# A change to a kernel

A Trainium2 kernel in raw Bass. Each change is traced through the code before it is run; then its result is given, and at the end why.

## The inputs

From the reference program:

~~~python
D_MODEL = 1024
BATCH = 1
SEQ = 1024
DEPTH = 1
DEC_BATCH = 8
DEC_SEQ = 4
PAST_LEN = 256
PAGE_SIZE = 128
HEAD_DIM = 64
N_HEADS = D_MODEL // HEAD_DIM
H_A = N_HEADS // 2
H_B = N_HEADS - H_A
KVH_B = 2
GROUP_B = H_B // KVH_B
IDX_HEADS = 8
IDX_DIM = 64
PATTERNS = ((128, 1), (512, 4), (2048, 16))
MAX_WINDOW = 2048
BAND = 128
TOPK_MAX = 256
QBLOCK = 128
ROPE_THETA = 500000.0
ROPE_DIM = HEAD_DIM // 4
D_FF = -(-8 * D_MODEL // (3 * 256)) * 256
EPS = 1e-6
PROJ_SIZES = (H_A * HEAD_DIM, H_A * HEAD_DIM, H_A * HEAD_DIM,
              H_B * HEAD_DIM, KVH_B * HEAD_DIM, KVH_B * HEAD_DIM,
              IDX_HEADS * IDX_DIM, IDX_DIM, IDX_HEADS)
PROJ_WIDTH = sum(PROJ_SIZES)
kernel_name = "hybrid_dilated_dsa_decoder_step"
_drawn_inputs = setup_inputs
def setup_inputs(seed: int = 0) -> dict:
    key = jax.random.key(seed)
    ks = jax.random.split(key, 24)
    f32 = jnp.float32
    n_pages = PAST_LEN // PAGE_SIZE
    n_pool = (5 * DEC_BATCH * n_pages + 3) // 4
    win_buf = min(MAX_WINDOW, PAST_LEN)
    nrm = lambda k, shape, scale=1.0: jax.random.normal(k, shape, f32) * scale
    gain = lambda k, shape: 1.0 + 0.02 * jax.random.normal(k, shape, f32)
    perm = jax.random.permutation(ks[8], n_pool)
    page_table = perm[:DEC_BATCH * n_pages].reshape(DEC_BATCH, n_pages).astype(jnp.int32)
    return {
        "x_prompt": nrm(ks[0], (BATCH, SEQ, D_MODEL)),
        "x_sample": nrm(ks[1], (DEC_BATCH, DEC_SEQ, D_MODEL)),
        "state_win_k": nrm(ks[2], (DEPTH, DEC_BATCH, win_buf, H_A, HEAD_DIM)),
        "state_win_v": nrm(ks[3], (DEPTH, DEC_BATCH, win_buf, H_A, HEAD_DIM)),
        "cache_k": nrm(ks[4], (DEPTH, n_pool, PAGE_SIZE, KVH_B, HEAD_DIM)),
        "cache_v": nrm(ks[5], (DEPTH, n_pool, PAGE_SIZE, KVH_B, HEAD_DIM)),
        "cache_idx_k": nrm(ks[6], (DEPTH, n_pool, PAGE_SIZE, IDX_DIM)),
        "page_table": page_table,
        "c_prompt": nrm(ks[7], (BATCH, D_MODEL)),
        "c_sample": nrm(ks[9], (DEC_BATCH, D_MODEL)),
        "w_ada": nrm(ks[10], (DEPTH, D_MODEL, 6 * D_MODEL), 0.5 * D_MODEL ** -0.5),
        "b_ada": nrm(ks[11], (DEPTH, 6 * D_MODEL), 0.02),
        "norm1_g": gain(ks[12], (DEPTH, D_MODEL)),
        "w_in": nrm(ks[13], (DEPTH, D_MODEL, PROJ_WIDTH), D_MODEL ** -0.5),
        "q_norm_a": gain(ks[14], (DEPTH, HEAD_DIM)),
        "k_norm_a": gain(ks[15], (DEPTH, HEAD_DIM)),
        "q_norm_b": gain(ks[16], (DEPTH, HEAD_DIM)),
        "k_norm_b": gain(ks[17], (DEPTH, HEAD_DIM)),
        "w_out": nrm(ks[18], (DEPTH, D_MODEL, D_MODEL), D_MODEL ** -0.5),
        "norm2_g": gain(ks[19], (DEPTH, D_MODEL)),
        "w_gate_up": nrm(ks[20], (DEPTH, D_MODEL, 2 * D_FF), D_MODEL ** -0.5),
        "w_down": nrm(ks[21], (DEPTH, D_FF, D_MODEL), D_FF ** -0.5),
    }
def setup_inputs(seed=0):
    import zlib
    import numpy as np
    out = dict(_drawn_inputs(seed))
    spreads = {}
    factors = {'norm1_g': 2.882,
     'q_norm_a': 8.0,
     'k_norm_a': 3.037,
     'q_norm_b': 8.0,
     'k_norm_b': 2.856,
     'norm2_g': 8.0}
    for name, (base, spread) in spreads.items():
        noise = np.random.default_rng([zlib.crc32(name.encode()), seed]).standard_normal(out[name].shape)
        drawn = base * np.exp(spread * noise) if base else spread * noise
        out[name] = __import__('jax').numpy.asarray(drawn.astype(out[name].dtype))
    for name, factor in factors.items():
        out[name] = (out[name] * factor).astype(out[name].dtype)
    return out
~~~

## The kernel

This version passes the check below. Parts that the changes do not touch are left out, as marked.

~~~python
from contextlib import ExitStack
import numpy as np
import concourse.bass as bass
from concourse import mybir
F32 = mybir.dt.float32
F32R = mybir.dt.float32r
BF16 = mybir.dt.bfloat16
U32 = mybir.dt.uint32
U8 = mybir.dt.uint8
I32 = mybir.dt.int32
ALU = mybir.AluOpType
ACT = mybir.ActivationFunctionType
AX = mybir.AxisListType
P = 128
D = 1024
KD = D // P
SEQ = 1024
# ... lines 18 to 20 left out
TOK = SEQ + NSAMP
THIRD = TOK // 3
NTILE = SEQ // P
HD = 64
# ... lines 25 to 32 left out
WCH = 256
# ... lines 34 to 36 left out
PERS_END = 20480
XB = 25344
def constants():
# ... lines 40 to 42 left out
    col = np.arange(1024)[None, :]
# ... lines 44 to 97 left out
    def at(self, name, shape, dt, off):
        size = int(np.prod(shape[1:])) * {F32: 4, F32R: 4, BF16: 2, U32: 4, U8: 1, I32: 4}[dt]
        self.end = off + (size + 31) // 32 * 32
        assert self.end <= self.size, (name, self.end)
        return self.nc.alloc_sbuf_tensor_at(name, list(shape), dt, offset=self.base + off)
def build(nc, A):
    T = Tensors(nc)
    ctx = ExitStack()
    with ctx:
        def sem(name):
            return ctx.enter_context(nc.semaphore(name))
        bank = [ctx.enter_context(nc.psum_tensor(f"bank{b}", [P, 512], F32)) for b in range(4)]
        wide = [ctx.enter_context(nc.psum_tensor(f"wide{b}", [P, 1024], F32)) for b in range(2)]
        ident = T.at("ident", [P, P], F32, 0)
# ... lines 112 to 120 left out
        S = dict(T=T, sem=sem, bank=bank, wide=wide, ident=ident, causal=causal, ones=ones, modT=modT,
# ... lines 122 to 127 left out
def first_head(T, S):
    sem = S["sem"]
    RAW = XB + 8 * KD * 1152
    SLOT0 = RAW + 12 * KD * WCH
    qn = [T.at("qn0", [P, NTILE, P], F32, RAW)]
    kn = [T.at("kn0", [P, NTILE, P], F32, T.end)]
# ... lines 134 to 136 left out
    mask_a = T.at("mask_a", [P, 1024], F32, T.end)
# ... lines 138 to 141 left out
    S.update(qn=qn, kn=kn, qst=qst, kst=kst, lst=lst, mask_a=mask_a, qS=qS, kH=kH, kL=kL)
    S.update(mask_in=sem("mask_in"), q_in=[sem(f"q_in{r}") for r in range(2)],
             kv_in=[sem(f"kv_in{r}") for r in range(2)], q_hi=sem("q_hi"), q_lo=sem("q_lo"), k_hi=sem("k_hi"),
             k_lo=sem("k_lo"), filled=sem("filled"), act_out=sem("act_out"), dve_out=sem("dve_out"))
def front(nc, A, S):
    T, sem, bank, wide = S["T"], S["sem"], S["bank"], S["wide"]
    ident, causal, ones, modT, vecT = S["ident"], S["causal"], S["ones"], S["modT"], S["vecT"]
# ... lines 149 to 173 left out
    pages = T.at("pages", [1, 16], I32, T.end)
# ... lines 175 to 183 left out
    raw = T.at("raw", [P, 3, KD, WCH], F32, T.end)
    WB = T.end
    whi = T.at("whi", [P, 2, KD, WCH], F32R, WB)
    wlo = T.at("wlo", [P, 2, KD, WCH], F32R, T.end)
    UB = T.end
# ... lines 189 to 191 left out
    LB = T.end
# ... lines 193 to 201 left out
    assert T.end <= WB
    iqn = T.at("iqn", [P, NTILE + 1, 512], F32, LB)
    ikH = T.at("ikH", [P, SEQ], F32R, T.end)
    ikL = T.at("ikL", [P, SEQ], F32R, T.end)
# ... lines 206 to 208 left out
    sco = T.at("sco", [P, sum(width)], F32, T.end)
    relu = T.at("relu", [P, 2, 1024], F32, WB)
# ... lines 211 to 218 stand in the diff
    ikTs = T.at("ikTs", [HD, NSEQ, PAST], F32, S["pers"] - 36 * P * 2)
    ikNew = T.at("ikNew", [HD, NSAMP], F32, T.end)
    assert T.end <= S["pers"]
    sig = T.at("sig", [P, sum(width)], F32, LB)
    junk = T.at("junk", [P, sum(width)], U8, LB + 18432)
    selG = T.at("selG", [P, 1024], F32, LB + 18432)
    selE = T.at("selE", [P, 1024], F32, T.end)
    assert T.end <= LB + 18432 + 8192
    tally = T.at("tally", [P, 896 + 1024], BF16, LB + 18432 + 4352)
# ... lines 228 to 238 left out
    CH = [("iq", IQ, 256), ("iq", IQ + 256, 256), ("ik", PROJ - P, P)]
    LATE = [("qa", QA, 256), ("qa", QA + 256, 256), ("ka", KA, 256), ("ka", KA + 256, 256), ("va", VA, 256),
            ("va", VA + 256, 256), ("qb", QB, 256), ("qb", QB + 256, 256), ("kv", KB, 256)]
    ada_at = 2 * D // WCH
    adas = [("ada", a * WCH, WCH) for a in range(6 * D // WCH)]
    order = adas[:ada_at] + CH
# ... lines 245 to 250 left out
    proj = [c for c in order if c[0] != "ada"]
    ada_no, proj_no = {}, {}
    for n, c in enumerate(order):
        (ada_no if c[0] == "ada" else proj_no)[n] = len(ada_no if c[0] == "ada" else proj_no)
    units = [(c, t) for c in range(len(proj)) for t in range(NTILE + 1)]
    NIDX = 3 * (NTILE + 1)
    ada_bank = [(bank[0], bank[1]) if a < ada_at else (bank[2 + a % 2], wide[1][:, 512 * (a % 2):512 * (a % 2) + 512])
                for a in range(len(adas))]
    late_bank = [bank[0], bank[1], wide[0][:, 0:512], wide[0][:, 512:1024]]
    def unit_bank(u):
        return bank[u % 2] if u < NIDX else late_bank[(u - NIDX) % 4]
    START = ["x0", "x1", "x2", "small", "x3", "x4", "ada0", "x5", "x6", "ada1", "x7", "x8", "ada2", "rs", "ada3",
             "ada4", "pages0", "ada5", "ada6", "pages1", "ada7"]
# ... lines 264 to 269 stand in the diff
    def normed(u):
        return kind(u) in ("qa", "ka", "qb", "kv")
    def roped(u):
        return normed(u) or kind(u) in ("iq", "ik")
    def heads(u):
        return {"kv": 2, "ik": 1}.get(kind(u), 4)
# ... lines 276 to 278 left out
    def stores(u):
        c, t = units[u]
        kd, col, _ = proj[c]
# ... lines 282 to 284 left out
        if kd in ("qa", "qb"):
            base = col - QA if kd == "qa" else 512 + col - QB
            r = [(A["scr_q"][tok, base:base + 256], 0, 256)]
        elif kd in ("ka", "va"):
# ... lines 289 to 305 left out
    nst = [0] * len(units)
# ... lines 307 to 309 left out
        nst[u] = tot[u % 4]
# ... lines 311 to 313 left out
    raw_in = [sem(f"raw_in{r}") for r in range(3)]
# ... lines 315 to 325 left out
    ada_mm = sem("ada_mm")
# ... lines 327 to 337 left out
    whi_done = sem("whi_done")
    wlo_done = sem("wlo_done")
# ... lines 340 to 347 left out
    unit_st = [sem(f"unit_st{r}") for r in range(4)]
# ... lines 349 to 382 left out
    with nc.Block() as block:
        @block.sync
        def _(sp):
# ... lines 386 to 393 left out
            sp.dma_start(ident[:], A["ident"]).then_inc(x_in[0], 16)
# ... lines 395 to 398 left out
            def load(n):
                kd, col, w = order[n]
                if n >= 3:
                    m = n - 3
                    if m in ada_no:
                        sp.wait_ge(ada_mm, ada_no[m] + 1)
                    else:
                        sp.wait_ge(whi_done, proj_no[m] + 1)
                        sp.wait_ge(wlo_done, proj_no[m] + 1)
                elif n == 2:
                    sp.wait_ge(small_t, 9)
                src = A["w_ada" if kd == "ada" else "w_in"][0, :, col:col + w].rearrange("(k p) n -> p k n", p=P)
                sp.dma_start(raw[:, n % 3, :, 0:w], src).then_inc(raw_in[n % 3], 16)
            def store(u):
# ... lines 413 to 418 left out
                for s in stores(u):
                    if len(s) == 4:
                        n = s[3]
                        src = ubuf[n * TSEQ:(n + 1) * TSEQ, u % 4, s[1]:s[2]]
# ... lines 423 to 439 stand in the diff
                load_x(t)
            first = ada_at + 3
            for n in range(2, first + 3):
                load(n)
                if n == ada_at + 1:
                    sp.wait_ge(x_lowT, NTILE + 1)
                    sp.wait_ge(x_highT, NTILE + 1)
# ... lines 447 to 462 stand in the diff
        def _(pe):
            def small():
                pe.wait_ge(consts_in, NCONST)
                pe.wait_ge(c_silu, 1)
                for k in range(KD):
                    pe.transpose(bank[0][:, k * 9:k * 9 + 9], crow[0:9, k * P:(k + 1) * P],
                                 ident[0:9, 0:9]).then_inc(small_t, 1)
                pe.transpose(bank[1][:, 0:64], vrow[:], ident[0:64, 0:64]).then_inc(small_t, 1)
# ... lines 471 to 491 left out
            def ada(n):
                a = ada_no[n]
                pe.wait_ge(small_e, 1)
                pe.wait_ge(raw_in[n % 3], 16 * (n // 3 + 1))
# ... lines 496 to 503 left out
                mm.then_inc(ada_mm, 1)
# ... lines 505 to 514 left out
            def project(n, turns=()):
# ... lines 516 to 518 left out
                pe.wait_ge(whi_done, c + 1)
                pe.wait_ge(wlo_done, c + 1)
# ... lines 521 to 529 left out
                for t in range(NTILE + 1):
# ... lines 531 to 534 left out
                    if t == 0:
                        pe.wait_ge(ada_nat, ada_at)
                        pe.wait_ge(ada_done, ada_at)
                    if u >= NIDX + 4:
                        pe.wait_ge(unit_read, u - 3)
                    elif u >= NIDX:
                        pe.wait_ge(unit_read, NIDX)
                    elif u >= 2:
                        pe.wait_ge(unit_read, u - 1)
                    if order[n][0] == "ik":
                        rows = P if t < NTILE else NSAMP
                        pe.wait_ge(ikf_out, min(2, (t * P + rows - 1) // THIRD) + 1)
                        pe.transpose(bank[u % 2][0:rows, 0:P], ikF[:, t * P:t * P + rows], ident[:]).then_inc(unit_mm, 1)
# ... lines 548 to 574 left out
            def indexer():
                pe.wait_ge(ada_done, ada_at)
# ... lines 577 to 620 left out
            def sample_indexer():
# ... lines 622 to 629 left out
                pe.transpose(bank[2][0:HD, 256:288], ikn[0:NSAMP, NTILE, :],
                             ident[0:NSAMP, 0:NSAMP]).then_inc(sx_tr, 1)
# ... lines 632 to 680 left out
            for x in range(6):
# ... lines 682 to 686 left out
                if x >= 2:
                    pe.wait_ge(S["dve_out"] if x % 2 else S["act_out"], x // 2)
# ... lines 689 to 691 left out
                mm.then_inc(S["filled"], 1)
        @block.scalar
        def _(act):
# ... lines 695 to 704 left out
            def ada_evac(a):
                act.wait_ge(ada_mm, a + 1)
# ... lines 707 to 715 left out
            def split_w(n):
                c = proj_no[n]
                w = order[n][2]
                act.wait_ge(raw_in[n % 3], 16 * (n // 3 + 1))
                if c >= 2:
                    act.wait_ge(unit_mm, (c - 1) * (NTILE + 1))
                if c == 3:
                    act.wait_ge(tr_fill, 4)
                if c == 4:
                    act.wait_ge(ix_acc, 48)
                act.activation(whi[:, c % 2, :, 0:w], raw[:, n % 3, :, 0:w], ACT.Copy).then_inc(whi_done, 1)
# ... lines 727 to 731 left out
            def unit(u):
                c, t = units[u]
                kd, col, w = proj[c]
                src = unit_bank(u)
                act.wait_ge(unit_mm, u + 1)
                if kd == "iq":
                    act.activation(iqn[:, t, col - IQ:col - IQ + 256], src[:, 0:256], ACT.Copy).then_inc(unit_read, 1)
# ... lines 739 to 744 left out
                else:
                    if u - NIDX >= 4:
                        act.wait_ge(unit_st[u % 4], 16 * nst[u - 4])
# ... lines 748 to 771 left out
            for th in range(3):
                cols = slice(th * THIRD, min((th + 1) * THIRD, SEQ))
                if th == 2:
                    act.wait_ge(scaled_x, 3)
                    act.activation(xhi[:, :, SEQ:TOK], xnorm[:, :, SEQ:TOK], ACT.Copy).then_inc(xhi_done, 1)
# ... lines 777 to 792 left out
            act.wait_ge(unit_rope, rope_before[NIDX])
            act.wait_ge(unit_mm, NIDX)
# ... lines 795 to 801 left out
            def copy_out(x):
# ... lines 803 to 806 left out
                else:
# ... lines 808 to 810 left out
                    act.activation(iqT[:, h % 2, 512:768], bank[2 + x % 2][:, 0:256], ACT.Copy).then_inc(tr_out, 1)
            iq_high(0)
            copy_out(0)
# ... lines 814 to 822 stand in the diff
                        act.wait_ge(ix_acc, n - 1)
                    L = (i + 1) * P
                    act.activation(relu[:, n % 2, 0:L], wide[n % 2][:, 0:L], ACT.Relu).then_inc(ix_relu, 1)
# ... lines 826 to 839 stand in the diff
                    act.activation(rlS[:, g, :], wide[1][:, 512 * g:512 * g + NEWW], ACT.Relu).then_inc(sx_relu, 1)
            ns = [n for n in range(ada_at + 3, len(order))]
            turns = []
# ... lines 843 to 851 stand in the diff
                        root(u - 1)
                        if u == NIDX:
# ... lines 854 to 856 left out
                        for q in tallies_after.get(u - NIDX, ()):
                            tally_wide(q)
                        if u == len(units) - 3:
                            act.wait_ge(S["q_in"][0], 16)
                            act.activation(S["qst"][:, :, 0, :], S["qn"][0][:, :, 0:HD], ACT.Copy).then_inc(S["q_hi"], 1)
                            act.wait_ge(S["kv_in"][0], 16)
                            act.activation(S["kst"][:], S["kn"][0][:, :, 0:HD].unsqueeze(2)
# ... lines 864 to 869 stand in the diff
            for x in (0, 2, 4):
                act.wait_ge(S["filled"], x + 1)
# ... lines 872 to 874 left out
        def _(pool):
# ... lines 876 to 880 left out
            def split_w(n):
                c = proj_no[n]
                w = order[n][2]
                pool.wait_ge(whi_done, c + 1)
                pool.tensor_tensor(wlo[:, c % 2, :, 0:w], raw[:, n % 3, :, 0:w],
                                   whi[:, c % 2, :, 0:w].bitcast(F32), ALU.subtract).then_inc(wlo_done, 1)
# ... lines 887 to 890 left out
            def rotate(u):
                c, t = units[u]
                kd, col, w = proj[c]
# ... lines 894 to 932 left out
            split_w(base + 1)
            for u in range(9):
                rotate(u)
            split_w(base + 2)
            for u in range(9, NIDX):
                rotate(u)
            pool.wait_ge(ik_split, 1)
            pool.tensor_tensor(ll[:], ikn[:, 0:NTILE, :].unsqueeze(2).to_broadcast([P, NTILE, 2, HD]),
                               kk[:].bitcast(F32), ALU.subtract).then_inc(ik_split, 1)
# ... lines 942 to 955 stand in the diff
                    u = c * (NTILE + 1) + t
                    if roped(u):
                        rotate(u)
                    if t == SPLIT_AT and q + 1 < len(ns):
                        split_w(ns[q + 1])
                    if u == len(units) - 3:
                        pool.wait_ge(S["q_hi"], 1)
                        pool.tensor_tensor(S["qst"][:, :, 1, :], S["qn"][0][:, :, 0:HD],
# ... lines 964 to 969 left out
        def _(v):
# ... lines 971 to 1003 left out
            def scaled(th):
# ... lines 1005 to 1031 left out
            v.wait_ge(ada_done, ada_at)
# ... lines 1033 to 1060 left out
            v.wait_ge(unit_read, NIDX)
            v.wait_ge(xlo_done, 3 * KD + 1)
            v.wait_ge(x_spilt, 16)
            def copy_out(x):
# ... lines 1065 to 1068 left out
                else:
# ... lines 1070 to 1072 left out
                    v.tensor_copy(iqT[:, h % 2, 0:512], bank[2][:]).then_inc(tr_out_v, 1)
# ... lines 1074 to 1247 left out
            for x in (1, 3, 5):
                v.wait_ge(S["filled"], x + 1)
                v.tensor_copy((S["qS"], S["kH"], S["kL"])[x // 2][0][:, 512:1024], bank[3][:]
                              ).then_inc(S["dve_out"], 1)
def attention(nc, A, S):
    T, sem, bank, wide = S["T"], S["sem"], S["bank"], S["wide"]
    ident, mask_b, moff = S["ident"], S["mask_b"], S["moff"]
    oT = T.at("oT", [P, KD, TOK], F32, PERS_END)
# ... lines 1256 to 1261 left out
    qn, kn, qst, kst, lst, mask_a, qS, kH, kL = [S[x] for x in ("qn", "kn", "qst", "kst", "lst", "mask_a", "qS", "kH",
                                                                "kL")]
    RAW = XB + 8 * KD * 1152
    SLOT0 = RAW + 12 * KD * WCH
    assert T.end <= RAW
    qS.append(T.at("qS1", [P, SEQ], F32R, SLOT0 + 4 * KD * WCH))
    kH.append(T.at("kH1", [P, SEQ], F32R, T.end))
    assert T.end <= SLOT0 + 8 * KD * WCH
    kL.append(T.at("kL1", [P, SEQ], F32R, SLOT0 + 8 * KD * WCH + 4 * SEQ))
    vS = T.at("vS", [P, 2, NTILE, P], F32R, T.end)
    osum = T.at("osum", [P, 2, 512], F32, T.end)
    pH.append(T.at("pH1", [P, 8, 4, P], F32R, T.end))
# ... lines 1274 to 1280 stand in the diff
    vn.append(T.at("vn1", [P, NTILE, P], F32, T.end))
    KT = PAST // P
# ... lines 1283 to 1286 left out
    pages = T.at("pages2", [1, 16], I32, T.end)
    rowsum = T.at("rowsum", [P, 16, NTILE], F32, T.end)
    rinv = T.at("rinv", [P, 16, NTILE], F32, T.end)
    assert T.end <= PERS_END
    ld = sem("s_load")
    kv_pg = sem("s_kv_pages")
    S.update(loaded=MIXER_A, kpg=kpg, qs=qs, knew=knew, vnew=vnew, pages=pages, ld=ld, kv_pg=kv_pg)
    n_pool = A["cache_k"].shape[1]
    NH = 16
# ... lines 1296 to 1302 stand in the diff
        return h % 2 if mixer_a(h) else (h - 8) // 4
    def kbuild(h):
# ... lines 1305 to 1311 left out
    def halves(h):
        first, second = slice(0, HD), slice(HD, P)
        return (first, second) if h % 2 == 0 else (second, first)
    kb_before = [sum(kbuild(g) for g in range(h)) for h in range(NH + 1)]
    vb_before = [sum(vbuild(g) for g in range(h)) for h in range(NH + 1)]
# ... lines 1317 to 1323 stand in the diff
        if kbuild(h):
            r += [("k", h, 0), ("k", h, 1), ("l", h, 0), ("l", h, 1)]
        return r
    SETUP_AT = (3, 4, 4, 5, 5, 6)
    at_step = {}
    for f in setup_fills(0):
        fills.append(f)
    for n in range(LAST):
        h, i = divmod(n, NTILE)
        at_step[n] = []
        late = []
        if h + 1 < NH:
            late = [f for f, at in zip(setup_fills(h + 1), SETUP_AT) if at == i]
        if TURN <= n < NSTEP + TURN:
            m = n - TURN
            for quad in range(m % NTILE // 4 + 1):
                at_step[n].append(len(fills))
                fills.append(("p", m, quad))
# ... lines 1342 to 1357 stand in the diff
        h, g = divmod(k, 2)
        for s in range(4):
            value_work[8 * h + 4 * g + 3 + TURN + 1 + s] = [(h, g, j) for j in range(s * (g + 1), (s + 1) * (g + 1))]
    fbank, after, group_after = [], [], {}
    user = {}
    def place(x, banks):
        b = min(banks, key=lambda b: user.get(b, ("fill", -1))[1] if user.get(b, ("fill", -1))[0] == "fill" else -1)
        fbank.append(b)
# ... lines 1366 to 1369 left out
    for n in range(LAST):
        k, s = divmod(n - (TURN + 4), 4)
        busy = 0 <= k < 2 * NH
# ... lines 1373 to 1375 left out
        for x in at_step[n]:
            place(x, (2, 3, 1 - k % 2) if busy and s >= SPARE_FROM else (2, 3))
    mask_in, q_in, kv_in, q_hi, q_lo, k_hi, k_lo, filled, act_out, dve_out = [
        S[x] for x in ("mask_in", "q_in", "kv_in", "q_hi", "q_lo", "k_hi", "k_lo", "filled", "act_out", "dve_out")]
    st_copy = sem("st_copy")
    v_hi = sem("v_hi")
    v_lo = sem("v_lo")
    zeroed = sem("zeroed")
    s_mm = sem("s_mm")
    s_max = sem("s_max")
    s_exp = sem("s_exp")
    o_mm = sem("o_mm")
# ... lines 1388 to 1397 stand in the diff
                    sp.wait_ge(q_lo, 2 * (p - 1))
                    if p <= 4:
                        sp.wait_ge(k_lo, 2 * (p - 1))
                        sp.wait_ge(v_lo, 2 * (p - 1))
                if p == 1:
                    for r in range(4):
                        sp.wait_ge(S["unit_st"][r], 16 * S["st_total"][r])
                if p:
                    src = A["scr_q"][0:SEQ, p * P:(p + 1) * P].rearrange("(t p) c -> p t c", p=P)
                    sp.dma_start(qn[p % 2][:], src).then_inc(q_in[p % 2], 16)
                if p < 4:
                    for dst, win in ((kn, A["win_k_p"]), (vn, A["win_v_p"]))[1 if p == 0 else 0:]:
                        src = win[0, 0, :, 2 * p:2 * p + 2, :].rearrange("(t p) h d -> p t (h d)", p=P)
                        sp.dma_start(dst[p % 2][:], src).then_inc(kv_in[p % 2], 16)
                elif p == 4:
                    for dst, rows in ((kn, A["k_p"]), (vn, A["v_p"])):
                        src = rows[0, 0].rearrange("(t p) h d -> p t (h d)", p=P)
                        sp.dma_start(dst[0][:], src).then_inc(kv_in[0], 16)
# ... lines 1416 to 1421 stand in the diff
            loads = [(qs[:, 0:512], A["scr_q"][SEQ:TOK, 0:512])] + [
                (qb_cols[:, :, a, :], A["scr_q"][SEQ:TOK, 512 + 256 * a:768 + 256 * a]
# ... lines 1424 to 1426 left out
            for n in range(NSEQ):
                r = slice(n * TSEQ, (n + 1) * TSEQ)
                loads.append((knew[r, 0:512], A["win_k_s"][0, n, PAST:PAST + TSEQ].rearrange("t h d -> t (h d)")))
                loads.append((vnew[r, 0:512], A["win_v_s"][0, n, PAST:PAST + TSEQ].rearrange("t h d -> t (h d)")))
# ... lines 1431 to 1436 stand in the diff
            p = h // 2
            e.wait_ge(q_in[p % 2], 16 * (p // 2 + 1))
        def wait_kv(e, h):
            p = min(h // 2, 4)
            e.wait_ge(kv_in[p % 2], 32 * (p // 2 + 1))
        @block.gpsimd
        def _(pool):
# ... lines 1444 to 1447 left out
            def highs(h):
                wait_q(pool, h)
                pool.wait_ge(filled, head_fills[h - 1][-1] + 1)
# ... lines 1451 to 1465 left out
            def lows(h):
# ... lines 1467 to 1470 left out
                if kbuild(h):
                    pool.wait_ge(k_hi, kb_before[h] + 1)
                    pool.tensor_tensor(lst[:], kn[r][:, :, cols].unsqueeze(2).to_broadcast([P, NTILE, 2, HD]),
                                       kst[:].bitcast(F32), ALU.subtract).then_inc(k_lo, 1)
            def low_v(h):
                r, cols = ksrc(h)
                if vbuild(h):
                    hi, lo = halves(h)
# ... lines 1479 to 1499 stand in the diff
                    pool.wait_ge(mask_in, 32)
                    pool.wait_ge(k_lo, 8)
                    pool.wait_ge(v_lo, 8)
                    pool.wait_ge(q_lo, 8)
                    for n in range(NSEQ):
                        for j in range(KT):
                            page = pool.value_load(pages[0:1, KT * n + j:KT * n + j + 1], min_val=0,
                                                   max_val=n_pool - 1)
# ... lines 1508 to 1515 stand in the diff
                if what and what[0] == "fill":
                    pe.wait_ge(act_out, act_before[what[1] + 1])
                    pe.wait_ge(dve_out, dve_before[what[1] + 1])
                elif what:
                    pe.wait_ge(o_out, what[1] + 1)
            def fill(x):
                kind, a, b = fills[x]
                dst = bank[fbank[x]]
                read(after[x])
                if kind == "p":
                    i = a % NTILE
                    last = min(4 * b + 4, i + 1)
# ... lines 1528 to 1537 stand in the diff
                        pe.wait_ge(q_lo, a + 1)
                    else:
                        pe.wait_ge(k_lo, kb_before[a] + 1)
                    for j in range(4):
                        mm = pe.transpose(dst[:, j * P:(j + 1) * P],
                                          src[:, 4 * b + j].rearrange("p a d -> p (a d)").bitcast(F32), ident[:])
                mm.then_inc(filled, 1)
            def scores(n):
                h, i = divmod(n, NTILE)
                if i == 0:
                    last = head_fills[h][-1] + 1
                    pe.wait_ge(act_out, act_before[last])
                    pe.wait_ge(dve_out, dve_before[last])
# ... lines 1551 to 1559 left out
            def values(h, g, j):
                nj = 4 * g + 4
                if j == 0:
                    last = step_fills[NTILE * h + 4 * g + 3][-1] + 1
                    pe.wait_ge(act_out, act_before[last])
                    pe.wait_ge(dve_out, dve_before[last])
# ... lines 1566 to 1575 left out
            for n in range(LAST):
# ... lines 1577 to 1579 left out
                for x in at_step[n]:
                    kind, a, _ = fills[x]
# ... lines 1582 to 1589 left out
        def _(act):
# ... lines 1591 to 1596 left out
            def evac(x):
                kind, a, b = fills[x]
# ... lines 1599 to 1601 left out
                act.wait_ge(filled, x + 1)
# ... lines 1603 to 1612 left out
            def stack_out(e, x):
                kind, h, half = fills[x]
# ... lines 1615 to 1622 left out
            for n in range(LAST):
                h, i = divmod(n, NTILE)
                if 1 <= n <= NSTEP:
                    m = n - 1
                    act.wait_ge(s_max, m + 1)
                    if m >= RING:
                        act.wait_ge(filled, step_fills[m - RING][-1] + 1)
# ... lines 1630 to 1635 left out
                for h, g, j in value_work[n]:
                    if j == 4 * g + 3:
                        hi, lo = halves(h)
                        act.wait_ge(o_mm, 2 * h + g + 1)
                        if 2 * h + g >= 2:
                            act.wait_ge(o_out, 2 * h + g - 1)
                        act.activation(osum[hi, g, :], bank[g][lo, :], ACT.Copy).then_inc(o_low, 1)
        @block.vector
        def _(v):
            def evac(x):
                kind, a, b = fills[x]
# ... lines 1647 to 1649 left out
                if kind == "p":
                    h, i = divmod(a, NTILE)
# ... lines 1652 to 1655 left out
                        v.wait_ge(o_mm, 2 * (h - 1) + g + 1)
                    v.tensor_tensor(pL[g][:, 4 * b:4 * b + nb, i % 4, :],
# ... lines 1658 to 1668 stand in the diff
                    r = a % 2 if kind == "q" else kbuf(a)
                    user = a - 2 if kind == "q" else last_k_user.get(a, -1)
                    if user >= 0:
                        v.wait_ge(s_mm, NTILE * (user + 1))
                    v.tensor_copy(dst[r][:, 512 * b:512 * b + 512], src[:]).then_inc(dve_out, 1)
            v.wait_ge(mask_in, 16)
            v.wait_ge(zeroed, 1)
            for n in range(LAST):
# ... lines 1677 to 1685 left out
                if n in inverse_at:
# ... lines 1687 to 1689 left out
                    v.reciprocal(rinv[r], rowsum[r]).then_inc(inverse, 1)
                for x in at_step[n]:
                    evac(x)
                for h, g, j in value_work[n]:
                    if j == 4 * g + 3:
                        hi, _ = halves(h)
                        v.wait_ge(o_low, 2 * h + g + 1)
                        v.tensor_tensor(oT[hi, h // 2, 512 * g:512 * g + 512], bank[g][hi, :], osum[hi, g, :],
                                        ALU.add).then_inc(o_out, 1)
def sample_attention(nc, A, S):
    T, sem, bank, wide = S["T"], S["sem"], S["bank"], S["wide"]
    ident, mask_sb, oT = S["ident"], S["mask_sb"], S["oT"]
    KT = PAST // P
    qs, knew, vnew, kpg, pages, ld, kv_pg = [S[x] for x in ("qs", "knew", "vnew", "kpg", "pages", "ld", "kv_pg")]
# ... lines 1704 to 1744 left out
    with nc.Block() as block:
# ... lines 1746 to 1773 left out
        def _(pe):
# ... lines 1775 to 1846 left out
            for x in range(4):
                pe.wait_ge(oe, x + 1)
                for c in range(4):
                    col = ((x // 2) * 4 + c) * 32
# ... lines 1851 to 1867 left out
        def _(v):
# ... lines 1869 to 1913 left out
            for x in range(4):
                g = x % 2
                v.wait_ge(om, x + 1)
                if x < 2:
                    src = wide[g][:, 0:512].rearrange("p (h d) -> p h d", d=HD)
                    v.tensor_tensor(ob[:, x, :].rearrange("p (h d) -> p h d", d=HD), src,
                                    headsel[:].unsqueeze(2).to_broadcast([P, 8, HD]), ALU.mult).then_inc(oe, 1)
                else:
                    src = wide[g][:, 512:640].rearrange("p (a d) -> p a d", a=2).unsqueeze(2).to_broadcast([P, 2, 4, HD])
                    v.tensor_tensor(ob[:, x, :].rearrange("p (a h d) -> p a h d", a=2, h=4), src,
                                    headsel[:].rearrange("p (a h) -> p a h", a=2).unsqueeze(3)
                                    .to_broadcast([P, 2, 4, HD]), ALU.mult).then_inc(oe, 1)
            v.wait_ge(xt, 1)
            v.tensor_copy(oT[:, :, SEQ:TOK], bank[3][:, 0:256].rearrange("p (k n) -> p k n", k=8))
def back(nc, A, S):
    T, sem, bank, wide = S["T"], S["sem"], S["bank"], S["wide"]
    ident, ones, modT, vecT, oT = S["ident"], S["ones"], S["modT"], S["vecT"], S["oT"]
# ... lines 1931 to 2002 left out
    with nc.Block() as block:
# ... lines 2004 to 2137 left out
        def _(act):
# ... lines 2139 to 2143 left out
            for th in range(3):
                for k in range(KD):
                    act.activation(ahi[:, k, third(th)], oT[:, k, third(th)], ACT.Copy).then_inc(o_hi, 1)
# ... lines 2147 to 2184 left out
            for th in range(3):
                if th == 2:
                    act.wait_ge(xn_s, 3)
                    act.activation(ahi[:, :, SEQ:TOK], xn[:, :, SEQ:TOK], ACT.Copy).then_inc(xn_hi, 1)
# ... lines 2189 to 2245 left out
        def _(v):
# ... lines 2247 to 2278 left out
            for th in range(3):
# ... lines 2280 to 2298 left out
                if th == 2:
                    v.wait_ge(xn_hi, 2 * KD + 1)
                    v.tensor_tensor(alo[:, :, SEQ:TOK], xn[:, :, SEQ:TOK], ahi[:, :, SEQ:TOK].bitcast(F32), ALU.subtract).then_inc(xn_lo, 1)
# ... lines 2302 to 2358 left out
            v.tensor_tensor(x1[:, :, SEQ:TOK], x1[:, :, SEQ:TOK], ysum[:], ALU.add).then_inc(y_s, 1)
# ... lines 2360 to 2364 left out
OUTPUTS = {
    "y_p": (1, SEQ, D), "y_s": (NSEQ, TSEQ, D),
    "win_k_p": (1, 1, SEQ, 8, HD), "win_v_p": (1, 1, SEQ, 8, HD),
    "k_p": (1, 1, SEQ, 2, HD), "v_p": (1, 1, SEQ, 2, HD), "ik_p": (1, 1, SEQ, HD),
# ... lines 2369 to 2371 left out
def program(nc, shapes):
    A = {}
    for name, (shape, dt) in shapes.items():
        A[name] = nc.dram_tensor(f"in_{name}", list(shape), dt, kind="ExternalInput").ap()
# ... lines 2376 to 2381 stand in the diff
    import concourse.bacc as bacc
    from concourse.bass_utils import run_bass_kernel_spmd
# ... lines 2384 to 2395 left out
~~~

## The check

Each version is built for the chip and then run in the instruction-level simulator with its race detector on. The run must end, and the outputs must be finite and agree with the reference within bounds. A version can fail by a data race, a semaphore race, a deadlock, NaN or inf, wrong values, a read of memory that it has not written, or a refusal by the build. The simulator fills memory that was never written with NaN and refuses most reads of bytes that still belong to an earlier tile.

## Change 1, to the kernel above

~~~diff
--- before.py
+++ after.py
@@ -211,8 +211,9 @@
     kk = T.at("kk", [P, NTILE, 2, HD], F32R, T.end)
     ll = T.at("ll", [P, NTILE, 2, HD], F32R, T.end)
     qst = T.at("qst", [P, 2, 6, 2, HD], F32R, T.end)
-    iqT = T.at("iqT", [P, 2, 6 * P], F32R, T.end)
-    assert T.end <= UB
+    assert T.end <= WB + 24 * KD * P
+    iqT = T.at("iqT", [P, 2, 6 * P], F32R, UB)
+    assert T.end <= LB
     pg = T.at("pg", [P, NSEQ, 2, HD], F32, WB + 24 * KD * P)
     ikF = T.at("ikF", [P, TOK], F32, UB)
     assert T.end <= LB
@@ -264,6 +265,7 @@
     AFTER_SAMPLE = 3
     x_bank = [(bank[2], bank[3]), (wide[0][:, 0:512], wide[0][:, 512:1024])]
     LOAD_AT = 7
+    EARLY_SPLIT = 2
     SPLIT_AT = 4
     def kind(u):
         return proj[units[u][0]][0]
@@ -423,17 +425,6 @@
                     else:
                         src = ubuf[0:rows, u % 4, s[1]:s[2]]
                     sp.dma_start(s[0], src).then_inc(unit_st[u % 4], 16)
-            def load_first_head():
-                for r in range(4):
-                    sp.wait_ge(unit_st[r], 16 * max(nst[u] for u in range(NIDX, NIDX + 3 * (NTILE + 1)) if u % 4 == r))
-                sp.wait_ge(whi_done, len(proj))
-                sp.wait_ge(wlo_done, len(proj))
-                sp.wait_ge(ada_mm, len(adas))
-                sp.dma_start(S["qn"][0][:], A["scr_q"][0:SEQ, 0:P].rearrange("(t p) c -> p t c", p=P)
-                             ).then_inc(S["q_in"][0], 16)
-                sp.dma_start(S["kn"][0][:], A["win_k_p"][0, 0, :, 0:2, :].rearrange("(t p) h d -> p t (h d)", p=P)
-                             ).then_inc(S["kv_in"][0], 16)
-                sp.dma_start(S["mask_a"][:], A["mask_a"]).then_inc(S["mask_in"], 16)
             load(0)
             load(1)
             for t in range(3, NTILE + 1):
@@ -447,16 +438,8 @@
                     sp.dma_start(A["scr_x"], xT[:]).then_inc(x_spilt, 16)
             for n in range(first, len(order)):
                 if n in proj_no:
-                    if n == first:
-                        load(n + 3)
                     for t in range(NTILE + 1):
                         store(proj_no[n] * (NTILE + 1) + t)
-                        if t == LOAD_AT and n + 6 < len(order):
-                            load(n + 6)
-                        if t == 1 and n + 1 == len(order):
-                            load_first_head()
-                elif n + 3 < len(order):
-                    load(n + 3)
             sp.wait_ge(x_spilt, 16)
             S.update(unit_st=unit_st, st_total=st_total)
         @block.tensor
@@ -814,9 +797,12 @@
             copy_out(2)
             copy_out(5)
             n = 0
+            pj = [n for n in range(ada_at + 3, len(order)) if n not in ada_no]
             for h in range(8):
                 if h + 1 < 8:
                     iq_high(h + 1)
+                if h == EARLY_SPLIT:
+                    split_w(pj[0])
                 for a, i in enumerate(IDXT):
                     act.wait_ge(ix_mm, n + 1)
                     if n >= 2:
@@ -826,14 +812,33 @@
                     n += 1
                     if a == 3 and h + 1 < 8:
                         copy_out(7 + 2 * h)
+            def load(n):
+                kd, col, w = order[n]
+                m = n - 3
+                if m in ada_no:
+                    act.wait_ge(ada_mm, ada_no[m] + 1)
+                else:
+                    act.wait_ge(whi_done, proj_no[m] + 1)
+                    act.wait_ge(wlo_done, proj_no[m] + 1)
+                src = A["w_ada" if kd == "ada" else "w_in"][0, :, col:col + w].rearrange("(k p) n -> p k n", p=P)
+                act.dma_start(raw[:, n % 3, :, 0:w], src).then_inc(raw_in[n % 3], 16)
+            def load_first_head():
+                for r in range(4):
+                    act.wait_ge(unit_st[r], 16 * max(nst[u] for u in range(NIDX, NIDX + 3 * (NTILE + 1)) if u % 4 == r))
+                act.wait_ge(whi_done, len(proj))
+                act.wait_ge(wlo_done, len(proj))
+                act.wait_ge(ada_mm, len(adas))
+                act.dma_start(S["qn"][0][:], A["scr_q"][0:SEQ, 0:P].rearrange("(t p) c -> p t c", p=P)
+                             ).then_inc(S["q_in"][0], 16)
+                act.dma_start(S["kn"][0][:], A["win_k_p"][0, 0, :, 0:2, :].rearrange("(t p) h d -> p t (h d)", p=P)
+                             ).then_inc(S["kv_in"][0], 16)
+                act.dma_start(S["mask_a"][:], A["mask_a"]).then_inc(S["mask_in"], 16)
             def tally_wide(q):
                 act.wait_ge(cand_ready, q + 1)
                 for a in (4, 5):
                     last = act.activation(tally[:, ioff[a] - ioff[4]:ioff[a] - ioff[4] + width[a]], sig[:, ioff[a]:ioff[a] + width[a]], ACT.Sign,
                                           bias=cand[:, a:a + 1].bitcast(F32), accum_out=cnt[:, a:a + 1])
                 last.then_inc(wide_tally, 1)
-            pj = [n for n in range(ada_at + 3, len(order)) if n not in ada_no]
-            split_w(pj[0])
             def sample_relu():
                 for g in range(2):
                     act.wait_ge(sx_mm, g + 1)
@@ -843,9 +848,13 @@
             for n in ns:
                 if n in ada_no:
                     ada_evac(ada_no[n])
+                    if n + 3 < len(order):
+                        load(n + 3)
                     turns.append(ada_no[n])
                 else:
                     c = proj_no[n]
+                    if n == ns[0]:
+                        load(n + 3)
                     for t in range(NTILE + 1):
                         u = c * (NTILE + 1) + t
                         unit(u)
@@ -864,6 +873,10 @@
                                            .to_broadcast([P, NTILE, 2, HD]), ACT.Copy).then_inc(S["k_hi"], 1)
                         if t == SPLIT_AT and pj.index(n) + 1 < len(pj):
                             split_w(pj[pj.index(n) + 1])
+                        if t == LOAD_AT and n + 6 < len(order):
+                            load(n + 6)
+                        if t == 1 and n + 1 == len(order):
+                            load_first_head()
             root(len(units) - 1)
             for a in turns:
                 ada_bias(a)
@@ -942,14 +955,15 @@
             pool.wait_ge(unit_rope, rope_before[NIDX])
             pool.dma_start(A["ik_p"][0, 0].rearrange("(t p) d -> p t d", p=P), ikn[:, 0:NTILE, :]).then_inc(ik_out, 16)
             pool.dma_start(A["ik_s"][0].rearrange("n t d -> (n t) d"), ikn[0:NSAMP, NTILE, :]).then_inc(ik_out, 16)
+            ns = [n for n in range(ada_at + 3, len(order)) if n not in ada_no]
             for h in range(8):
                 pool.wait_ge(iq_hi, h + 1)
                 pool.tensor_tensor(qst[:, h % 2, :, 1, :], iqn[:, 2:NTILE, h * HD:(h + 1) * HD],
                                    qst[:, h % 2, :, 0, :].bitcast(F32), ALU.subtract).then_inc(iq_lo, 1)
+                if h == EARLY_SPLIT:
+                    split_w(ns[0])
             pool.wait_ge(ik_out, 32)
-            ns = [n for n in range(ada_at + 3, len(order)) if n not in ada_no]
             pool.wait_ge(ix_mm, 48)
-            split_w(ns[0])
             for q, n in enumerate(ns):
                 c = proj_no[n]
                 for t in range(NTILE + 1):
@@ -1274,7 +1288,7 @@
     pL.append(T.at("pL1", [P, 8, 4, P], F32R, T.end))
     qn.append(T.at("qn1", [P, NTILE, P], F32, T.end))
     nmax = T.at("nmax", [P, 4], F32, T.end)
-    rexp = T.at("rexp", [P, 4, 2, HD], F32, T.end)
+    rrow = T.at("rrow", [P, 512], F32, T.end)
     MIXER_A = T.end
     vn = [T.at("vn0", [P, NTILE, P], F32, T.end)]
     kn.append(T.at("kn1", [P, NTILE, P], F32, T.end))
@@ -1296,7 +1310,7 @@
     NSTEP = NH * NTILE
     SPARE_FROM = 1
     TURN = 3
-    LAST = NSTEP + TURN + 7
+    LAST = NSTEP + TURN + 5
     def mixer_a(h):
         return h < 8
     def kbuf(h):
@@ -1317,7 +1331,6 @@
     last_k_user = {h: max(g for g in range(h) if kbuf(g) == kbuf(h)) for h in range(1, NH) if kbuild(h)
                    and any(kbuf(g) == kbuf(h) for g in range(h))}
     inverse_at = {8 * (2 * (u // 2) + 1) + 4 * (u % 2) + 3 + TURN + 2: u for u in range(NH)}
-    scale_at = {n + 3: u for n, u in inverse_at.items()}
     fills = []
     def setup_fills(h):
         r = [("q", h, 0), ("q", h, 1)]
@@ -1342,16 +1355,13 @@
         for f in late:
             at_step[n].append(len(fills))
             fills.append(f)
-        if n in scale_at:
-            at_step[n].append(len(fills))
-            fills.append(("r", scale_at[n] // 2, scale_at[n] % 2))
     def by_act(f):
-        return f[0] == "p" or f[0] != "r" and f[2] == 0
+        return f[0] == "p" or f[2] == 0
     def by_dve(f):
-        return f[0] in ("p", "r") or f[2] == 1
+        return f[0] == "p" or f[2] == 1
     act_before = [sum(by_act(f) for f in fills[:x]) for x in range(len(fills) + 1)]
     dve_before = [sum(by_dve(f) for f in fills[:x]) for x in range(len(fills) + 1)]
-    head_fills = {h: [x for x, f in enumerate(fills) if f[0] not in ("p", "r") and f[1] == h] for h in range(NH)}
+    head_fills = {h: [x for x, f in enumerate(fills) if f[0] != "p" and f[1] == h] for h in range(NH)}
     step_fills = {m: [x for x, f in enumerate(fills) if f[0] == "p" and f[1] == m] for m in range(NSTEP)}
     value_work = {n: [] for n in range(LAST)}
     for k in range(2 * NH):
@@ -1388,10 +1398,25 @@
     o_low = sem("o_low")
     o_out = sem("o_out")
     inverse = sem("row_inverse")
-    widened = sem("inverse_widened")
+    inverse_out = sem("inverse_written")
+    inverse_in = sem("inverse_rows_in")
+    scaled = sem("rows_scaled")
     with nc.Block() as block:
         @block.sync
         def _(sp):
+            def inverse_rows(u):
+                p, g = divmod(u, 2)
+                sp.wait_ge(inverse, u + 1)
+                for h in range(2):
+                    sp.dma_start(A["scr_r"][2 * p + h, 4 * g:4 * g + 4].rearrange("t q -> q t"),
+                                 rinv[:, 2 * p + h, 4 * g:4 * g + 4]).then_inc(inverse_out, 16)
+                sp.wait_ge(inverse_out, 32 * (u + 1))
+                if u:
+                    sp.wait_ge(scaled, u)
+                for h in range(2):
+                    src = A["scr_r"][2 * p + h:2 * p + h + 1, 4 * g:4 * g + 4].rearrange("o t q -> o (t q)")
+                    sp.dma_start(rrow[HD * h:HD * h + HD, :],
+                                 src.partition_broadcast(HD).rearrange("p o n -> p (o n)")).then_inc(inverse_in, 16)
             sp.dma_start(pages[:], A["page_table"].rearrange("n p -> (n p)").unsqueeze(0)).then_inc(mask_in, 16)
             for p in range(NH // 2):
                 if p >= 2:
@@ -1416,6 +1441,9 @@
                 for dst, src in ((A["win_k_s"], A["state_win_k"]), (A["win_v_s"], A["state_win_v"])):
                     sp.dma_start(dst[0, p, 0:PAST].rearrange("s h d -> s (h d)"),
                                  src[0, p].rearrange("s h d -> s (h d)")).then_inc(st_copy, 16)
+                if p >= 2:
+                    inverse_rows(2 * p - 4)
+                    inverse_rows(2 * p - 3)
             sp.wait_ge(s_max, 8 * NTILE)
             qb_cols = qs[:, 512:1024].rearrange("p (h a d) -> p h a d", h=4, a=2)
             sp.wait_ge(v_lo, vb_before[NH])
@@ -1431,6 +1459,8 @@
             for dst, src in loads:
                 sp.dma_start(dst, src).then_inc(ld, 16)
             S["n_ld"] = 16 * len(loads)
+            for u in range(NH - 4, NH):
+                inverse_rows(u)
             sp.wait_ge(ld, S["n_ld"])
             sp.wait_ge(st_copy, 32 * NSEQ)
         def wait_q(e, h):
@@ -1479,21 +1509,19 @@
                     pool.wait_ge(v_hi, vb_before[h] + 1)
                     pool.tensor_tensor(vS[:, h % 2, :, lo], vn[r][:, :, cols],
                                        vS[:, h % 2, :, hi].bitcast(F32), ALU.subtract).then_inc(v_lo, 1)
-            def widen(u):
+            def scale_rows(u):
                 p, g = divmod(u, 2)
-                pool.wait_ge(inverse, u + 1)
-                if u:
-                    pool.wait_ge(filled, fills.index(("r", (u - 1) // 2, (u - 1) % 2)) + 1)
-                pool.tensor_copy(rexp[:], rinv[:, 2 * p:2 * p + 2, 4 * g:4 * g + 4]
-                                 .rearrange("p h t -> p t h").unsqueeze(3).to_broadcast([P, 4, 2, HD])
-                                 ).then_inc(widened, 1)
+                pool.wait_ge(inverse_in, 32 * (u + 1))
+                pool.wait_ge(o_out, 2 * (2 * p + 1) + g + 1)
+                o = oT[:, p, 512 * g:512 * g + 512]
+                pool.tensor_tensor(o, o, rrow[:], ALU.mult).then_inc(scaled, 1)
             low_v(0)
             for h in range(1, NH):
                 highs(h)
                 lows(h)
                 if h >= 3 and h % 2:
-                    widen(h - 3)
-                    widen(h - 2)
+                    scale_rows(h - 3)
+                    scale_rows(h - 2)
                 high_v(h)
                 low_v(h)
                 if h == 10:
@@ -1508,8 +1536,8 @@
                             pool.dma_start(kpg[:, n, j, :],
                                            A["cache_k"][0, bass.ds(page, 1)].rearrange("a p h d -> (a p) (h d)")
                                            ).then_inc(kv_pg, 16)
-            widen(14)
-            widen(15)
+            scale_rows(14)
+            scale_rows(15)
         @block.tensor
         def _(pe):
             def read(what):
@@ -1528,10 +1556,6 @@
                     for j in range(4 * b, last):
                         mm = pe.transpose(dst[:, (j - 4 * b) * P:(j - 4 * b + 1) * P],
                                           prob[:, a % RING, j * P:(j + 1) * P], ident[:])
-                elif kind == "r":
-                    pe.wait_ge(widened, 2 * a + b + 1)
-                    for j in range(4):
-                        mm = pe.transpose(dst[:, j * P:(j + 1) * P], rexp[:, j].rearrange("p h d -> p (h d)"), ident[:])
                 else:
                     src = {"q": qst, "k": kst, "l": lst}[kind]
                     if kind == "q":
@@ -1658,11 +1682,6 @@
                                     src[:, 0:nb * P].rearrange("p (j n) -> p j n", n=P),
                                     pH[g][:, 4 * b:4 * b + nb, i % 4, :].bitcast(F32),
                                     ALU.subtract).then_inc(dve_out, 1)
-                elif kind == "r":
-                    v.wait_ge(filled, x + 1)
-                    v.wait_ge(o_out, 2 * (2 * a + 1) + b + 1)
-                    o = oT[:, a, 512 * b:512 * b + 512]
-                    v.tensor_tensor(o, o, src[:], ALU.mult).then_inc(dve_out, 1)
                 else:
                     v.wait_ge(filled, x + 1)
                     dst = {"q": qS, "k": kH, "l": kL}[kind]
@@ -2376,6 +2395,7 @@
     for name, shape in OUTPUTS.items():
         A[name] = nc.dram_tensor(f"out_{name}", list(shape), F32, kind="ExternalOutput").ap()
     A["scr_q"] = nc.dram_tensor("scr_q", [TOK, D], F32, kind="Internal").ap()
+    A["scr_r"] = nc.dram_tensor("scr_r", [16, NTILE, P], F32, kind="Internal").ap()
     A["scr_x"] = nc.dram_tensor("scr_x", [P, KD, TOK], F32, kind="Internal").ap()
     build(nc, A)
 def kernel(**inputs):
~~~

### Trace

**Step 1. The hunks.**
- Front layout: `iqT` moves from behind `qst` to `UB`; the bounds become `WB + 24 * KD * P` and `LB`.
- `EARLY_SPLIT = 2` is new.
- SP loses `load_first_head` and the loads `n + 3` and `n + 6`. ACT gains them, touching `raw`, `raw_in`, `q_in`, `kv_in` and `mask_in`.
- ACT and Pool run the first late `split_w` at h == 2.
- Attention: `rexp` becomes `rrow` [P, 512]; `LAST` drops by 2; the "r" fills, `scale_at` and `widened` go.
- `inverse_out`, `inverse_in` and `scaled` are new. SP gains `inverse_rows`, and Pool's `widen` becomes `scale_rows`.
- PE and DVE lose their "r" branches. DRAM gains `scr_r` [16, 8, 128].

**Step 2. Does the early split overwrite live bytes?** `relu` takes WB..WB+8192, `kk` to 12288, `ll` to 16384, `qst` (6144 bytes) to 22528. The bound is 24576, so it holds. The first late projection is c = 3, slot 1: `whi` at WB+8192..16384 lies over `kk` and `ll`, and `wlo` at WB+24576..32768. ACT waits `tr_fill` 4 for c == 3. `iqT` copies begin at fill 4, so fills 0..3 are the `kk`/`ll` transposes. The old `iqT` (22528..28672) would have met `wlo` slot 1; it has moved. `pg` also lies there, but "pages0" and "pages1" in `START` precede the projections. Slot 1's earlier PE readers are covered by `unit_mm` 18. Safe.

**Step 3. Does `iqT` at UB meet `ikF` or `ubuf`?** `ikF` is read by the "ik" transposes. ACT waits `unit_mm` NIDX and DVE waits `unit_read` NIDX before their copies. ACT also waits for the index ropes. `ubuf` is rewritten by `unit(NIDX)` only after all 48 `ix_mm` on ACT. The 6144 bytes are checked by `assert T.end <= LB`; the sizes of the other tensors there are left out.

**Step 4. Can ACT's loads block themselves?** `first` = 11. SP loads through n = 13. ACT at n = 11 issues load(14): m = 11 needs `whi_done` 4 and `wlo_done` 4, and both come from the early split. At h == 2 ACT splits after `iq_high(3)`; Pool splits after its third low part, waiting only for `whi_done` 4. At t = 4 ACT splits 14, having loaded it. At t = 7 load(17) needs `wlo_done` 5. Pool gives that after rotating t = 4, whose root ACT issues at t = 5. For an ada n, load(n+3) waits `ada_mm` of n, already passed in `ada_evac`. The order matches the former SP sequence. Each `raw_in` predecessor was waited for before its slot is reloaded. No cycle.

**Step 5. `load_first_head` on ACT.** In the last projection at t = 1 it waits for old stores, `whi_done` 12, `wlo_done` 12 and `ada_mm` 24, all produced without later ACT work. ACT then waits `q_in[0]` 16 and `kv_in[0]` 16 at t = 6, so `qn0` and `kn0` have landed. No printed line in `front` waits for `mask_in`. The `mask_a` DMA can therefore be in flight when the block ends.

**Step 6. Who else increments `mask_in`?** Attention's SP begins with `sp.dma_start(pages[:], ...).then_inc(mask_in, 16)`. DVE then does `v.wait_ge(mask_in, 16)`, which is meant for `mask_a`; Pool waits 32. Formerly both DMAs were issued in program order from SP. Now `mask_a` is issued from ACT and `pages` from SP. Is there a wait between them? SP waits for none before `pages`. Does the block boundary order them? It would order issue. Completion is another matter: attention itself waits at p == 1 for `unit_st` left over from front, so stores do outlive the block. The Trainium skill's DMA page says completion is not FIFO even per issuing engine, and that two DMAs in flight sharing a semaphore can meet a wait with the wrong increments. `pages` is 64 bytes and `mask_a` is 512 KiB. The value 16 can thus come from `pages` or a mix, and DVE would go on to read `mask_a`. An order provided by SP's queue, if that was what the earlier version relied on, is gone. DVE's tail in front is partly left out; a `mask_in` wait there cannot be seen.

**Step 7. `inverse_rows`.** u = 0: SP waits `inverse` 1 (step 16), writes two rows, waits `inverse_out` 32, then loads both halves of `rrow`, and `inverse_in` reaches 32. u = 1 waits `scaled` 1, so `rrow` is free and the two `inverse_in` groups never overlap. u = 15 is computed at step 132; `inverse_out` ends at 512. Values: `scr_r[2p+h, t, q]` lands at partitions 64h.., column 128t+q, which is the layout of `oT[:, p, ...]`. The write is [128, 4] with a DRAM stride of 128 elements: slow, one descriptor per element, but the DMA page does not forbid it. The broadcast source is [64, 512], matching the destination.

**Step 8. Pool and SP against each other.** At h = 3 Pool waits `inverse_in` 32 and 64 and `o_out` 3 and 4, the last at step 22. SP at p = 2 issues its loads first, then serves u = 0, 1. p = 3 needs `v_lo` 4, which Pool gives after `scale_rows(1)`. In general `scale_rows(h-2)` waits for step 8h-2, while head h+1's fills start at 8h+3 and head h's values at 8h+7. Pool completes the `v_lo` count that SP's last loads wait for before scaling u = 12, 13, so those loads can pass before `inverse_rows(12)`. No cycle in the printed lines.

**Step 9. Tail and legality.** The last value work is 120+4+3+4+3 = 134, below `LAST` = 136. `rrow` has 2048 bytes, as `rexp` had. Pool's multiply is fp32 and SBUF only. `o_out` covers both heads because DVE adds in order. Sample loads lie clear of `rrow`: `qs` above `MIXER_A`, `knew` and `vnew` below `PERS_END`.

**Step 10. Weighing.** Overlays, rings and row scaling hold up. The remaining fault is `mask_in`: two DMAs from two engines, neither ordered after the other, and a wait of 16 that either can meet. The forecast is a semaphore race on `mask_in`, with an unseen wait or an ordering at the block's end as the chief way to a pass.

Verdict before the run: it fails with a semaphore race (chance of passing: 42 in 100).

### Result

The version was refused by the build.

~~~text
ValueError: Your last dimension for scr_r ap.ap=[[1, 128], [128, 4]] isn't contiguous! This results in O(n) DMAs for 1 element each. Fix or silence with `dma_start(..., allow_slow_non_contiguous=True)` or `with nc.allow_non_contiguous_dma(reason=...)`, which add [1, 1] padding
  line 125, in build: attention(nc, A, S)
  line 1405, in attention: @block.sync
  line 1445, in _: inverse_rows(2 * p - 4)
  line 1411, in inverse_rows: sp.dma_start(A["scr_r"][2 * p + h, 4 * g:4 * g + 4].rearrange("t q -> q t"),
~~~

## Trying a fix

The build refuses the first DMA of `inverse_rows`: the `scr_r` access pattern is [[1, 128], [128, 4]], so its last dimension has 4 elements that stand 128 apart. The change declared `scr_r` as [16, NTILE, P] and wrote it through `rearrange("t q -> q t")`, while `rinv` has q on partitions and t innermost. Each element would need its own descriptor. A repair must keep the last dimension contiguous on both DRAM sides; allowing the slow form would only silence the check. Storing each group as [P, 4] makes write and broadcast read contiguous. `rrow` then holds column 4q+t, so Pool must take it as t, q against `oT`'s 128t+q. The other DMA, reading `scr_r`, needs the same layout. Step 6's unordered `mask_in` increments are mended too, by a wait before `pages`.

~~~diff
--- before.py
+++ after.py
@@ -1409,5 +1409,5 @@
                 sp.wait_ge(inverse, u + 1)
                 for h in range(2):
-                    sp.dma_start(A["scr_r"][2 * p + h, 4 * g:4 * g + 4].rearrange("t q -> q t"),
+                    sp.dma_start(A["scr_r"][2 * (2 * p + h) + g],
                                  rinv[:, 2 * p + h, 4 * g:4 * g + 4]).then_inc(inverse_out, 16)
                 sp.wait_ge(inverse_out, 32 * (u + 1))
@@ -1415,7 +1415,9 @@
                     sp.wait_ge(scaled, u)
                 for h in range(2):
-                    src = A["scr_r"][2 * p + h:2 * p + h + 1, 4 * g:4 * g + 4].rearrange("o t q -> o (t q)")
+                    row = 2 * (2 * p + h) + g
+                    src = A["scr_r"][row:row + 1].rearrange("o q t -> o (q t)")
                     sp.dma_start(rrow[HD * h:HD * h + HD, :],
                                  src.partition_broadcast(HD).rearrange("p o n -> p (o n)")).then_inc(inverse_in, 16)
+            sp.wait_ge(mask_in, 16)
             sp.dma_start(pages[:], A["page_table"].rearrange("n p -> (n p)").unsqueeze(0)).then_inc(mask_in, 16)
             for p in range(NH // 2):
@@ -1515,5 +1517,6 @@
                 pool.wait_ge(o_out, 2 * (2 * p + 1) + g + 1)
                 o = oT[:, p, 512 * g:512 * g + 512]
-                pool.tensor_tensor(o, o, rrow[:], ALU.mult).then_inc(scaled, 1)
+                o = o.rearrange("p (t q) -> p t q", q=P)
+                pool.tensor_tensor(o, o, rrow[:].rearrange("p (q t) -> p t q", t=4), ALU.mult).then_inc(scaled, 1)
             low_v(0)
             for h in range(1, NH):
@@ -2396,5 +2399,5 @@
         A[name] = nc.dram_tensor(f"out_{name}", list(shape), F32, kind="ExternalOutput").ap()
     A["scr_q"] = nc.dram_tensor("scr_q", [TOK, D], F32, kind="Internal").ap()
-    A["scr_r"] = nc.dram_tensor("scr_r", [16, NTILE, P], F32, kind="Internal").ap()
+    A["scr_r"] = nc.dram_tensor("scr_r", [32, P, 4], F32, kind="Internal").ap()
     A["scr_x"] = nc.dram_tensor("scr_x", [P, KD, TOK], F32, kind="Internal").ap()
     build(nc, A)
~~~

Both DRAM patterns now end in unit-step runs, of 4 and of 512 elements, and the 32 rows of [P, 4] hold the same 16384 values. Pool's permuted view pairs 128t+q with 4q+t. `mask_a` is issued before attention, so the new SP wait ends, and the `pages` increment follows the counted ones. The remaining risk is a fault in the moved loads or in the row scaling that the build error hid; the printed waits show none. Chance of passing: 77 in 100.

The patched version passed the check.

The run confirms that the [32, P, 4] layout builds and gives right values; it was not run on a chip. The patch cures the fault and keeps the change. The try's "must" was stricter than the rule: the message also offers an opt-out, which would have kept the write at one element per descriptor. It gives up Pool's unit-step read of `rrow`, now 4 elements apart. The added `mask_in` wait holds SP's `pages` and later loads until `mask_a` lands. "unordered" rests partly on lines left out, and no run tested that wait alone.

## Why change 1 failed

The deciding rule comes from the message: in raw Bass, as here, `dma_start` refuses an access pattern whose last dimension is not contiguous, unless the call or its context opts out. The DMA page of the Trainium skill gives the reason in cost, one descriptor per element, and advises a rearrangement that makes the last dimension contiguous.

Before the change the row inverses never went through DRAM. Pool widened `rinv` into `rexp` in SBUF and PE transposed it, so no DMA had to turn q and t around.

On a chip. The build refuses this version, so no program exists and nothing reaches a chip.

The trace in hindsight. Step 7 stood on the exact place. It wrote "slow, one descriptor per element" and closed there, so a cost was noted and the builder's own guard was not considered. The printed `rearrange("t q -> q t")` beside a `dma_start` with no opt-out showed the pattern.

Step 9 checked legality for the Pool multiply and `rrow`, but not for the new DMA operand. Step 10 then ranked a runtime race first, although a build refusal comes before any run.

Step 6's `mask_in` concern was never run by itself. With completion unordered across DMA engines, a wait of 16 is sure of `mask_a` only if the `pages` increment is ordered after that wait or after the increments of `mask_a`. The patched version supplies the second order, so its pass does not tell whether the wait was needed.

Step 4 treated entry 14 of `order` as a projection without saying why. The lines that build the late part of `order` are left out, but the printed loads support it: `load(n + 3)` at `ns[0]` and at each ada entry, and `load(n + 6)` at a projection, load every entry once if each late projection but the last is followed by two ada entries.

To carry over. When a change adds a `dma_start` whose DRAM side is transposed or strided, by `rearrange` or otherwise, write out its [step, count] pairs before tracing any semaphore. If the last step is more than 1, expect a refusal unless the call or its context opts out, and look for a DRAM layout that leaves the last dimension contiguous on both the write and the read.
